# A change to a kernel

A Trainium2 kernel in raw Bass. Each change is traced through the code before it is run; then its result is given, and at the end why.

## The inputs

From the reference program:

~~~python
D_MODEL = 2048
BATCH = 1
SEQ = 256
DEPTH = 1
ATT_HEADS = 16
ATT_KV_HEADS = 2
ATT_HEAD_DIM = 64
ATT_WIDTH = ATT_HEADS * ATT_HEAD_DIM
ATT_KV_WIDTH = ATT_KV_HEADS * ATT_HEAD_DIM
WINDOW = 128
ATT_BLOCK = 128
ROPE_DIM = ATT_HEAD_DIM // 4
ROPE_THETA = 500000.0
M_HEADS = 4
M_QK_DIM = 128
M_V_DIM = 256
M_QK_WIDTH = M_HEADS * M_QK_DIM
M_WIDTH = M_HEADS * M_V_DIM
M_CHUNK = 64
CONV_WIDTH = 4
D_FF = 5632
NORM_EPS = 1e-6
NEG_INF = -1e30
N_MOD = 9
PROJ_SIZES = (ATT_WIDTH, ATT_KV_WIDTH, ATT_KV_WIDTH,
              2 * M_QK_WIDTH, M_WIDTH,
              M_HEADS, M_HEADS, M_WIDTH,
              2 * D_MODEL)
PROJ_OUT = sum(PROJ_SIZES)
kernel_name = "hybrid_swa_mlstm_macaron_adaln"
_drawn_inputs = setup_inputs
def setup_inputs(seed: int = 0) -> dict:
    key = jax.random.key(seed)
    ks = jax.random.split(key, 24)
    f32 = jnp.float32
    D = D_MODEL
    def nrm(k, shape, scale):
        return jax.random.normal(k, shape, f32) * scale
    x = nrm(ks[0], (BATCH, SEQ, D), 1.0)
    c = nrm(ks[1], (BATCH, D), 1.0)
    offset = jax.random.randint(ks[2], (BATCH, 1), 0, 4096, dtype=jnp.int32)
    positions = (offset + jnp.arange(SEQ, dtype=jnp.int32)[None, :]).astype(jnp.int32)
    return {
        'x': x,
        'c': c,
        'positions': positions,
        'w_ada': nrm(ks[3], (DEPTH, D, N_MOD * D), 0.5 * D ** -0.5),
        'b_ada': nrm(ks[4], (DEPTH, N_MOD * D), 0.02),
        'norm1_g': 1.0 + nrm(ks[5], (DEPTH, D), 0.02),
        'ffn1_w_in': nrm(ks[6], (DEPTH, D, 2 * D_FF), D ** -0.5),
        'ffn1_w_out': nrm(ks[7], (DEPTH, D_FF, D), D_FF ** -0.5),
        'norm2_g': 1.0 + nrm(ks[8], (DEPTH, D), 0.02),
        'w_in': nrm(ks[9], (DEPTH, D, PROJ_OUT), D ** -0.5),
        'conv_w': nrm(ks[10], (DEPTH, CONV_WIDTH, 2 * M_QK_WIDTH), CONV_WIDTH ** -0.5),
        'conv_b': nrm(ks[11], (DEPTH, 2 * M_QK_WIDTH), 0.02),
        'b_igate': nrm(ks[12], (DEPTH, M_HEADS), 0.1),
        'b_fgate': jnp.linspace(3.0, 6.0, M_HEADS, dtype=f32)[None, :] + nrm(ks[13], (DEPTH, M_HEADS), 0.1),
        'sinks': nrm(ks[14], (DEPTH, ATT_HEADS), 1.0),
        'mlstm_norm_g': 1.0 + nrm(ks[15], (DEPTH, M_WIDTH), 0.02),
        'w_att_up': nrm(ks[16], (DEPTH, ATT_WIDTH, D), ATT_WIDTH ** -0.5),
        'w_mlstm_up': nrm(ks[17], (DEPTH, M_WIDTH, D), M_WIDTH ** -0.5),
        'w_out': nrm(ks[18], (DEPTH, D, D), D ** -0.5),
        'norm3_g': 1.0 + nrm(ks[19], (DEPTH, D), 0.02),
        'ffn2_w_in': nrm(ks[20], (DEPTH, D, 2 * D_FF), D ** -0.5),
        'ffn2_w_out': nrm(ks[21], (DEPTH, D_FF, D), D_FF ** -0.5),
        'final_g': 1.0 + nrm(ks[22], (D,), 0.02),
    }
def setup_inputs(seed=0):
    import zlib
    import numpy as np
    out = dict(_drawn_inputs(seed))
    spreads = {}
    factors = {'b_ada': 3.692,
     'norm1_g': 8.0,
     'norm2_g': 8.0,
     'conv_b': 200.0,
     'b_igate': 200.0,
     'sinks': 64.0,
     'mlstm_norm_g': 173.365,
     'norm3_g': 24.266,
     'final_g': 22.374,
     'conv_w': 4.383}
    for name, (base, spread) in spreads.items():
        noise = np.random.default_rng([zlib.crc32(name.encode()), seed]).standard_normal(out[name].shape)
        drawn = base * np.exp(spread * noise) if base else spread * noise
        out[name] = __import__('jax').numpy.asarray(drawn.astype(out[name].dtype))
    for name, factor in factors.items():
        out[name] = (out[name] * factor).astype(out[name].dtype)
    return out
~~~

## The kernel

This version passes the check below. Parts that the changes do not touch are left out, as marked.

~~~python
from contextlib import ExitStack
import numpy as np
import concourse.bass as bass
from concourse import mybir
F32 = mybir.dt.float32
F32R = mybir.dt.float32r
I32 = mybir.dt.int32
ALU = mybir.AluOpType
ACT = mybir.ActivationFunctionType
AX = mybir.AxisListType
P = 128
NC = 512
# ... lines 13 to 23 left out
GROUPS = 6
STAGES = [(0, ((0,), (1,))), (1, ((0, 1),)), (2, ((0, 1),)),
          (2, ((2,), (3,))), (1, ((2, 3),)), (0, ((2, 3),)),
          (0, ((4,), (5, 6))), (1, ((4, 5, 6),)), (2, ((4, 5, 6),)),
          (2, ((7,), (8, 9), (10, 11))), (1, ((7, 8, 9, 10, 11),)), (0, ((7, 8, 9, 10, 11),))]
# ... lines 29 to 37 left out
        self.n, self.c0, self.a0, self.b0, self.nat0 = n, c0, a0, b0, nat0
        self.per = per if isinstance(per, tuple) else (per,) * n
    def at(self, i):
        return self.c0 + sum(self.per[:i])
def build(nc, x, x_t, c, cols, positions, w_ada, w_first, ffn1_w_in, ffn1_w_out, w_proj, w_rest, w_gates,
          b_igate, b_fgate, sinks, w_att_up, w_mlstm_up, w_out, ffn2_w_in, ffn2_w_out, final_g, out, MQK2, CONV):
    T, D = x.shape[0] * x.shape[1], x.shape[2]
    TT = T // P
    KD = D // P
# ... lines 47 to 71 left out
    plan = {}
    total = [0, 0, 0, 0]
    def plan_phase(name, iters, chunks, a, b, nat=0):
        plan[name] = Phase(iters, chunks, *total)
# ... lines 76 to 91 left out
    SH1, SC1, GT1, SH2, SC2, GT2, SH3, SC3, GT3 = range(9)
    HALF_ROWS = [(GT1, q) for q in range(4)] + [(m, half) for m in (SH2, SC2, GT2, SH3, SC3, GT3) for half in (0, 1)]
    ROWS_OUT = (GT1, GT2, GT3)
    ROW_TILES = [8 if m == GT1 else 16 for m, _ in HALF_ROWS]
    TILES = [(row, sub) for row in range(len(HALF_ROWS)) for sub in range(ROW_TILES[row])]
    def tile_col(t):
        row, sub = TILES[t]
        m, part_ = HALF_ROWS[row]
        return m * KD + part_ * (ROW_TILES[row] // 2) + sub // 2, sub % 2
    n_tiles = {}
    def ada_plan(name, counts):
# ... lines 103 to 113 stand in the diff
    ada_plan("gates", [0, 1, 0, 0, 1, 1, 1, 0] + [0, 1, 1, 0, 1, 1, 1, 0] * 2 + [0, 1, 0, 0, 1, 1, 0, 0])
    tiles_at = {}
    t = 0
    for cidx in sorted(n_tiles):
# ... lines 118 to 123 left out
    for cidx in sorted(tiles_at):
        for t in tiles_at[cidx]:
            load_at.setdefault(cidx + (AHEAD if t in gates_tiles else 0), []).append(t)
    ring_of = {}
    for ring in (gates_tiles, [t for t in range(len(TILES)) if t not in gates_tiles]):
# ... lines 129 to 140 stand in the diff
        return [b for _, b in first_blocks()[2 * u:2 * u + 2]]
    def stage_of(u):
        return [s for s, _ in first_blocks()[2 * u:2 * u + 2]][0]
    NEW = {kt: next(u for u in range(N_UNITS) if kt in [b[0] for b in unit_blocks(u)]) for kt in range(12)}
# ... lines 145 to 181 stand in the diff
    BY_ACT = [plan["ffn1_in1"].nat0 + i for i in range(1, PARTS[1])] + [plan[name].nat0 + i for name, n in (("ffn1_in2", PARTS[2] - 1), ("up", 3),
                                                  ("ffn2_in0", PARTS[0]), ("ffn2_in1", PARTS[1]), ("ffn2_in2", PARTS[2] - 1))
# ... lines 184 to 196 left out
    with ExitStack() as ctx:
        def sb(name, shape, dt=F32):
            return ctx.enter_context(nc.sbuf_tensor(name, shape, dt))
        def psum(name, shape):
            return ctx.enter_context(nc.psum_tensor(name, shape, F32))
        def sem(name):
            return ctx.enter_context(nc.semaphore(name))
        h = sb("h", [P, TT, D])
        with nc.sbuf_tensor("raw", [P, RING, 4, NC], F32) as raw:
# ... lines 206 to 209 left out
        with nc.sbuf_tensor("n_t", [P, KD, T], F32) as n_t:
# ... lines 211 to 213 left out
        with ExitStack() as inner:
            hid_hi = inner.enter_context(nc.sbuf_tensor("hid_hi", [P, KD, T], F32R))
            with nc.sbuf_tensor("hid_t", [P, KD, T], F32) as hid_t:
# ... lines 217 to 219 left out
            gt_row = inner.enter_context(nc.sbuf_tensor("gt_row", [P, D], F32))
            with nc.sbuf_tensor("seam_raw", [P, 4, NC], F32) as seam_raw:
                pass
            with nc.sbuf_tensor("seam_lo", [P, 4, NC], F32R) as seam_lo:
                pass
            with nc.sbuf_tensor("s_in", [P, 2, 4, 2, P], F32R) as s_in:
# ... lines 226 to 231 left out
            part = inner.enter_context(nc.sbuf_tensor("part", [P, 5, 2, TT, NC], F32))
# ... lines 233 to 244 left out
        (gate_w,), (s_new,), (s_out_lo, s_out_hi) = shared(
            [("gate_w", [P, 2, ADA_W], F32)],
            [("s_new", [P, 4, 2, P], F32)],
            [("s_out_lo", [P, 4, 2, P], F32R), ("s_out_hi", [P, 4, 2, P], F32R)])
# ... lines 249 to 255 left out
        (t23,), (rs_row,), (t23_lo,), (x_cols,), (r_row, _), (dgm_lo, dgm) = shared(
            [("t23", [P, 2, 2, NC], F32)],
            [("rs_row", [P, T], F32)],
            [("t23_lo", [P, 2, 2, NC], F32R)],
            [("x_cols", [P, 4, T], F32)],
            [("r_row", [P, MH, T], F32), ("r_pad", [P, TT, MH, P], F32)],
# ... lines 262 to 282 left out
        mod = sb("mod", [P, 9 * KD])
# ... lines 284 to 295 left out
        pa = psum("pa", [P, TT, NC])
        pb = psum("pb", [P, TT, NC])
# ... lines 298 to 311 left out
        xt0_lo = sem("xt0_lo")
# ... lines 313 to 318 stand in the diff
        s_hi_ok = sem("s_hi_ok")
# ... lines 320 to 334 left out
        s_dve = sem("s_dve")
        part_ok = sem("part_ok")
# ... lines 337 to 340 left out
        unit_used = sem("unit_used")
        ada_done = sem("ada_done")
        mod_ok = sem("mod_ok")
        pa_free = sem("pa_free")
        pb_free = sem("pb_free")
# ... lines 346 to 352 left out
        gt2_in = sem("gt2_in")
        gt3_out = sem("gt3_out")
        gt3_in = sem("gt3_in")
        h_ok = sem("h_ok")
# ... lines 357 to 430 left out
        at = 0
# ... lines 432 to 436 left out
        gate_rows = nc.dram_tensor("gate_rows", [3, D], F32, kind="Internal").ap()
# ... lines 438 to 499 left out
        def _(sp):
# ... lines 501 to 512 left out
            def store_gate(m, done):
                sp.wait_ge(mod_ok, mod_count(m))
                sp.dma_start(gate_rows[ROWS_OUT.index(m):ROWS_OUT.index(m) + 1, :].rearrange("a (k p) -> p (a k)", p=P),
                             mod[:, m * KD:(m + 1) * KD], allow_slow_non_contiguous=True).then_inc(done, 16)
            def load_gate(row, done, landed):
                sp.wait_ge(done, 16)
                sp.dma_start(gt_row[:, :], gate_rows[row:row + 1, :].broadcast_to([P, D])).then_inc(landed, 16)
            def load(ph, i, j, src, kn, w=NC):
# ... lines 521 to 530 left out
                sp.dma_start(raw_of(ph, i, j)[:, 0:kn, 0:w], src).then_inc(raw_in[slot_of(ph, i, j)], 16)
            def load_pair(f, ab):
                if f == 0:
                    sp.wait_ge(ada_done, len(TILES))
                else:
                    sp.wait_ge(x_used, PRODUCTS * (f - 1) + (B22 if ab else B21) + 1)
                sp.dma_start(pair[:, ab, :, :], fast_columns(*JOBS[f], ab)).then_inc(pair_in[ab], 16)
            def load_fast(name, i):
                f, ph = FAST[name, i], plan[name]
                plain = fast_plain(name, i)[::2]
                for b, j, half, k in plain:
# ... lines 542 to 544 left out
                    if name[5] == "i":
                        g = sum(PARTS[:int(name[-1])]) + i
                        src = w_ffn_in[2][g + (j // 3) * FB, :, k:k + 4, :]
                    else:
                        k += 4 * sum(PARTS[:int(name[-1])])
# ... lines 550 to 556 stand in the diff
            def ffn_chunk(name, i, g, pos, j):
                src = w_ffn_in[int(name[3])][g + (j // 4) * FB, :, (j % 4) * 4:(j % 4) * 4 + 4, :]
                load(plan[name], i, pos, src, 4)
            def load_x_t(piece):
                k0, k1 = XT_PIECES[piece]
                sp.dma_start(n_t[:, k0:k1, :], x_t[:, k0:k1, :]).then_inc(xt_in[piece], 16)
            sp.dma_start(c_in[:, :], c).then_inc(c_ok, 16)
            for tt in range(TT):
# ... lines 565 to 582 stand in the diff
                                load(plan[name], i, j, w_first[pos], 4)
                                load_ada(plan[name].at(i) + j)
# ... lines 585 to 588 left out
                        for j in range(8):
# ... lines 590 to 595 stand in the diff
                            if (name, i, j) == ("ffn2_in0", 0, 7):
                                store_gate(GT3, gt3_out)
                    over(sp, ng, ffn_in)
                    name = f"ffn{f}_out{p}"
                    def ffn_out(b, first, name=name, g0=g0, ng=ng):
                        if (name, b // 2) in FAST:
                            if b % 2 == 0:
                                load_fast(name, b // 2)
                            if (name, b) == ("ffn2_out2", 0):
                                sp.wait_ge(x_used, PRODUCTS * FAST["ffn2_out2", 0])
                                sp.dma_start(fin_row[:, :], final_g.rearrange("(a d) -> a d", a=1).broadcast_to([P, D]))\
# ... lines 607 to 612 stand in the diff
                            if (name, b, j) == ("ffn1_out2", 3, 3):
                                load_seam(w_proj[0, :, 0:4, :])
                    over(sp, 4, ffn_out)
                    g0 += ng
# ... lines 617 to 639 left out
            def wout(i, first):
# ... lines 641 to 651 left out
            for tt, c0, w, by in LAST_ORDER:
                done[by] += 1
                sp.wait_ge(fin_dve if by == "dve" else fin_act, done[by])
                cols = slice(c0, c0 + w)
                sp.dma_start(out_tok[:, tt, cols], scaled[:, tt, cols]).then_inc(stored, 16)
            sp.wait_ge(stored, 16 * len(LAST_ORDER))
        @block.gpsimd
        def _(pool):
# ... lines 660 to 670 left out
            for own in (0, 2 * P):
                pool.affine_select(out=mask[:, own:own + P], in_=mask[:, own:own + P], compare_op=ALU.is_ge, fill=NEG,
# ... lines 673 to 692 stand in the diff
        def m_cols(hd, qk):
# ... lines 694 to 701 left out
        def _(pe):
            def unit(ph, i, j, half, k0, n, a_hi, a_lo, bank, start, stop, w=NC, on=False, tts=(0, 1),
                     row=None, c0=0, used=True, rest=None, scale_row=None):
# ... lines 705 to 868 left out
            def out_phase(ph, kn, nat_last, norm=0):
                last = list(units(4, kn))[-TAIL.get(norm, 8):]
                for b in range(4):
                    name = next(n for n in plan if plan[n] is ph)
                    if (name, b // 2) in FAST:
                        if b % 2 == 0:
                            fast_body(name, b // 2, nat_last)
                        continue
                    bank, free, use0 = (pa, pa_free, ph.a0) if b % 2 == 0 else (pb, pb_free, ph.b0)
                    pe.wait_ge(free, use0 + b // 2)
                    if b == 0 and nat_last - 1 in OFF_PE:
                        pe.wait_ge(nat_lo, 2 * (nat_last - 1 if ph is plan["wout"] else nat_last))
                    for j, half, k0, n in units(4, kn):
                        if b == 0 and k0 <= 4 * (kn - 1) < k0 + n:
                            pe.wait_ge(nat_lo, 2 * (nat_last + 1))
                        if b == 0 and ph is plan["wout"] and k0 == 8:
                            pe.wait_ge(nat_lo, 2 * nat_last)
                        if norm == 1 and 0 < b < 3 and (j, half) == (2, 0):
                            h_turns(norm, b)
                        if norm and b == 3 and (j, half) >= last[0][:2]:
                            if (j, half) == last[0][:2]:
                                for tt in range(TT):
                                    if (norm, tt) == (3, 1):
                                        last_columns(ph, b, last)
                                        continue
                                    for j_, half_, k0_, n__ in last:
                                        if norm < 3 and (tt, j_, half_) == (0, 2, 0):
                                            h_turns(norm, b)
                                        mm = unit(ph, b, j_, half_, k0_, n__, hid_hi, hid_lo, bank, (j_, half_) == (0, 0),
                                                  k0_ + n__ == 4 * kn, tts=(tt,),
                                                  row=(norm, norm - 1) if norm < 3 and (tt, j_, half_) == (1, 3, 0) else None)
                                    if tt == 0:
                                        mm.then_inc(tt_done, 1)
                            continue
                        unit(ph, b, j, half, k0, n, hid_hi, hid_lo, bank, (j, half) == (0, 0),
                             k0 + n == 4 * kn)
                        if b == 0 and (j, half) == ((1, 1) if ph is plan["wout"] else (0, 1)) and nat_last not in OFF_PE:
                            if ph is plan["wout"]:
                                pe.wait_ge(nat_hi, 2 * nat_last)
                            transposes(nat_last)
# ... lines 909 to 930 left out
            def first_unit(ph, u):
                blocks, s = unit_blocks(u), stage_of(u)
                w_hi, w_lo, s0 = hi_of(ph, 0, u // 2, u % 2), lo_of(ph, 0, u // 2), 2 * (u % 2)
                new = [kt for kt, _, _ in blocks if NEW[kt] == u]
                def bank(m):
                    _, g, ab = blocks[m]
                    return ((pa, pb), (px, pq))[set_of(g)][ab]
                places = [(m, tt, slice(tt * P, (tt + 1) * P)) for m in (0, 1) for tt in range(TT)]
                pe.wait_ge(hi_done, u + 1)
                if new:
                    pe.wait_ge(xt0_hi, max(new) + 1)
# ... lines 942 to 948 stand in the diff
                    pe.wait_ge(xt0_lo, max(new) + 1)
                for m, tt, tok in places:
                    pe.matmul(bank(m)[:, tt, :], act_lo[:, blocks[m][0], tok], w_hi[:, m, 0:NC],
# ... lines 952 to 956 left out
                mm.then_inc(unit_used, 1)
            def first_body(ph):
# ... lines 959 to 965 left out
                pe.wait_ge(s_dve, 2)
                keep_busy(8)
                for u in range(N_UNITS):
                    first_unit(ph, u)
            def partial_body(ph, i, g):
# ... lines 971 to 977 stand in the diff
                    if n_ in (0, 2) and g > 0:
                        pe.wait_ge(bank_ok, seed_at(g, n_ // 2))
                    if g == 0 and n_ < 2:
                        pe.wait_ge(xt0_lo, kt + 2)
                    unit(ph, i, j, half, kt, n, act_hi, act_lo, (pa, pb)[n_ // 2], False, n_ % 2 == 1, on=True)
# ... lines 983 to 1149 left out
        def _(act):
# ... lines 1151 to 1232 left out
            def fast_body(name, i, nat_last=0):
# ... lines 1234 to 1236 left out
                last = len(plain)
                for n_, (b, j, half, k0) in enumerate(plain):
# ... lines 1239 to 1260 left out
                    if inner and i == ph.n - 1 and n_ == 8:
                        s_casts(name.replace("in", "out"))
# ... lines 1263 to 1269 stand in the diff
                    ins = act.activation(buf_b[:, tt, :], h[:, tt, b * NC:(b + 1) * NC], ACT.Square,
                                         accum_out=ss4[:, tt, b:b + 1])
                ins.then_inc(ss_ok, 1)
# ... lines 1273 to 1283 left out
            def out_phase(ph, kn, nat_last, sq=None, norm=0):
                name = next(n for n in plan if plan[n] is ph)
                for b in range(4):
                    if (name, b // 2) in FAST:
                        if b % 2 == 0:
                            fast_body(name, b // 2, nat_last)
# ... lines 1290 to 1295 stand in the diff
                            move_blocks(nat_last - 1, kn - 2, range(3 * n_ + 4, 3 * n_ + 7))
                            if n_ == 3:
                                nat_evac_at(nat_last - 1, kn - 2)
                        if b == 0 and n_ in (4, 5) and nat_last in BY_ACT:
                            move_blocks(nat_last, kn - 1, range(8 * n_ - 32, 8 * n_ - 24))
                        if b == 0 and n_ in (2, 3) and nat_last in BY_BOTH:
                            last_moves(nat_last, kn - 1, (2 * n_ - 4, 2 * n_ - 3))
                        if b == 0 and n_ == (4 if nat_last in BY_BOTH else 5):
                            nat_evac_at(nat_last, kn - 1)
                        if b > 0 and n_ == 5 and sq is not None:
                            squares(sq + b, b - 1)
                        if b == 3 and n_ == 3 and norm:
                            root_table()
                        if 0 < b < 3 and n_ == 7 and norm == 1:
                            h_evac(norm, 2 * b - 2)
                            h_evac(norm, 2 * b - 1)
                        if norm == 2 and (b, n_) in ((2, 6), (3, 5)):
                            h_evac(norm, 2 * b - 4)
                            h_evac(norm, 2 * b - 3)
# ... lines 1315 to 1328 left out
            def half_root(n, tt):
                act.wait_ge(h_half, n) if tt == 0 else act.wait_ge(h_ok, H_BLOCKS[n] + 4)
                sq = act.activation(buf_b[:, tt, :], h[:, tt, 3 * NC:], ACT.Square, accum_out=ss4[:, tt, 3:4])
# ... lines 1332 to 1355 left out
            def final_scale(tt):
                act.wait_ge(fin_r, tt + 1)
                act.wait_ge(fin_g, 3)
                for t, c0, w, by in LAST_ORDER:
                    if t == tt and by == "act":
                        part_ = scaled[:, tt, c0:c0 + w]
                        act.activation(part_, part_, ACT.Identity, scale=st[:, 6, tt:tt + 1]).then_inc(fin_act, 1)
            def norm(n, sh, n_):
# ... lines 1364 to 1380 left out
            def first_body(ph):
                def first_hi(kt):
# ... lines 1383 to 1431 stand in the diff
                        nat_evac_at(nb - 2, i - 2)
                    if n_ == 3 and g == 0:
                        set_aside()
# ... lines 1435 to 1440 stand in the diff
                    nat_evac_at(nb - 1, i - 1)
            def rows_load(k):
                if k == 0:
                    act.dma_start(pos_i[:, :], positions.rearrange("a (t p) -> (a p) t", p=P),
                                  allow_slow_non_contiguous=True).then_inc(rows_in, 16)
                if k == 1:
                    act.dma_start(sink_row[:, :], sinks.broadcast_to([P, HQ])).then_inc(rows_in, 16)
                if k == 2:
                    act.dma_start(gb_row[:, 0, :], b_igate.broadcast_to([P, MH])).then_inc(rows_in, 16)
                if k == 3:
                    act.dma_start(gb_row[:, 1, :], b_fgate.broadcast_to([P, MH])).then_inc(rows_in, 16)
            def silu(k):
                def run(i):
                    act.wait_ge(unit_used, 2 * k.at(i) + k.per[i])
                    if k.nat0 + i > 0:
                        act.wait_ge(nat_ok, k.nat0 + i)
                    if k.nat0 + i - 1 in BY_ACT:
                        act.wait_ge(nat_tr, 2 * (k.nat0 + i))
                    act.activation(buf_a[:, :, :], pa[:, :, :], ACT.Silu).then_inc(pa_free, 1)
# ... lines 1460 to 1465 left out
            def ffn(f, mid):
                for p, ng in enumerate(PARTS):
                    ph = plan[f"ffn{f}_in{p}"]
                    for i in range(ng):
# ... lines 1470 to 1479 left out
                        if (f, p, i) == (1, 2, 2):
# ... lines 1481 to 1487 stand in the diff
            act.activation(warm[:, :], zero[:, :], ACT.Silu)
# ... lines 1489 to 1498 left out
            def evac(ph, bank, free, after, dst, func, c0):
                def run(i):
                    act.wait_ge(consts, 2)
                    act.wait_ge(unit_used, 2 * (ph.at(i)) + after)
                    act.activation(dst[:, :, bass.ds(i * (2 * NC) + c0, NC)], bank[:, :, :], func)\
                        .then_inc(free, 1)
# ... lines 1505 to 1622 left out
            def up(i, first):
                for n_, (j, half, k0, n) in enumerate(units(4, 4)):
# ... lines 1625 to 1633 left out
                    if n_ == (5 if first else 3):
                        if first:
                            act.wait_ge(pa_free, gp.a0 + 4)
                            act.wait_ge(pb_free, gp.b0 + 4)
# ... lines 1638 to 1640 left out
                    if not first and n_ >= 6:
                        move_blocks(ph.nat0 + i - 1, i - 1, range(2 * n_ - 12, 2 * n_ - 10))
                    if i > 1 and n_ < 6:
                        move_blocks(ph.nat0 + i - 2, i - 2, range(2 * n_ + 4, 2 * n_ + 6))
# ... lines 1645 to 1651 stand in the diff
            final_scale(0)
            last_root()
        @block.vector
        def _(dve):
# ... lines 1656 to 1660 left out
            def split(ph, i, j, half, n, w=NC):
                u = 2 * (ph.at(i) + j) + half
                dve.wait_ge(hi_done, u + 1)
                s = slice(2 * half, 2 * half + n)
# ... lines 1665 to 1672 stand in the diff
                for t in tiles_at.get(cidx, ()):
# ... lines 1674 to 1677 left out
                    dve.scalar_tensor_tensor(out=wt, in0=wt, scalar=1.0, in1=cond_row[:, half * ADA_W:(half + 1) * ADA_W],
                                             op0=ALU.mult, op1=ALU.mult, accum_out=macc[:, half, col:col + 1])\
# ... lines 1680 to 1686 stand in the diff
                wt = start_home(k)
                dve.scalar_tensor_tensor(out=wt, in0=wt, scalar=1.0, in1=cond_row[:, :], op0=ALU.mult, op1=ALU.mult,
                                         accum_out=macc[:, 0, m * KD + kt:m * KD + kt + 1]).then_inc(s_dve, 1)
            def start_mod(kt):
                sc, sh = (slice(m * KD + kt, m * KD + kt + 1) for m in (SC1, SH1))
                dve.wait_ge(s_dve, 2 * kt + 2)
# ... lines 1693 to 1708 left out
            def norm_t(n, piece):
# ... lines 1710 to 1714 left out
                row = pr[:, tok].unsqueeze(1).broadcast_to([P, 2, len(tts) * P])
# ... lines 1716 to 1902 left out
            def ffn_in(name, ng, mid):
                ph = plan[name]
                def body(i, first):
# ... lines 1906 to 1911 left out
                    for n_, (j, half, k0, n) in enumerate(units(8, 4)):
# ... lines 1913 to 1917 left out
                        nb = ph.nat0 + i - 1
                        if not first and nb in BY_ACT and n_ == 3:
                            turn_square(nb)
                        if not first and nb in BY_DVE and 4 <= n_ < 12:
# ... lines 1922 to 1927 stand in the diff
                            angles()
                        if (name, i) == ("ffn2_in0", 0) and n_ > 8:
                            first_sums(n_)
                over(dve, ng, body)
# ... lines 1932 to 1942 left out
            def partial_body(ph, i, mid, last):
                nb = ph.nat0 + i
                for n_ in range(4):
# ... lines 1946 to 1952 left out
                    if n_ % 2 == 1:
# ... lines 1954 to 1968 stand in the diff
                use = (ph.a0 if b % 2 == 0 else ph.b0) + b // 2 + 1
                dve.wait_ge(free, use)
                hs = h[:, :, b * NC:(b + 1) * NC]
                dve.tensor_tensor(hs, hs, buf_a[:, :, :], ALU.add).then_inc(h_ok, 1)
            def last_gated(n, ph, gate, tt):
                if tt == 0:
# ... lines 1975 to 1981 stand in the diff
                    link(ins)
                else:
                    ins.then_inc(pb_free, 1)
            def last_added(n, ph, tt):
                if tt == 1:
                    dve.wait_ge(pb_free, ph.b0 + 2)
                hs = h[:, tt, 3 * NC:]
                dve.tensor_tensor(hs, hs, buf_a[:, tt, :], ALU.add).then_inc((h_half, h_ok)[tt], 1)
# ... lines 1990 to 2016 left out
            def final_scale(tt):
# ... lines 2018 to 2020 left out
                for t, c0, w, by in LAST_ORDER:
                    part_ = scaled[:, tt, c0:c0 + w]
# ... lines 2023 to 2078 left out
            def out_phase(name, kn, nat_last, hid_tail, gate):
                ph = plan[name]
                for b in range(4):
                    if (name, b // 2) in FAST:
                        if b % 2 == 0:
                            fast_body(name, b // 2, nat_last=nat_last, hid_tail=hid_tail)
                        continue
                    for n_, (j, half, k0, n) in enumerate(units(4, kn)):
                        if (b, n_) == (0, 2) and nat_last in BY_BOTH:
                            hid_tail()
                            last_square(nat_last)
                        split(ph, b, j, half, n)
                        if b == 0 and n_ == (1 if name == "ffn1_out0" else 3) and nat_last not in BY_BOTH:
                            hid_tail()
                        if b == 0 and n_ in (2, 3) and nat_last in BY_BOTH:
                            last_blocks(kn - 1, (2 * n_ - 4, 2 * n_ - 3))
                        if b == 0 and n_ == 3 and nat_last in BY_ACT:
                            turn_square(nat_last)
# ... lines 2097 to 2103 stand in the diff
                        if name == "wout" and b in (1, 2) and n_ > 3:
                            if n_ == 4:
                                dve.wait_ge(h_ok, H_BLOCKS[2] + b)
                            turn_h(b - 1, (2 * n_ - 8, 2 * n_ - 7))
                        if name == "wout" and b in (2, 3) and n_ < 4:
                            turn_h(b - 2, (2 * n_ + 8, 2 * n_ + 9))
                        if (b, n_) == (1, 1) and name == "ffn1_out2":
                            gains(SC2, "g2")
                        if (b, n_) == (1, 1) and name == "wout":
                            gains(SC3, "g3")
                        if n_ == 4 and b == 0 and name == "wout":
                            nat_evac(nat_last - 1, kn - 2)
                        if b == 0 and n_ == (4 if nat_last in BY_BOTH else 5):
                            nat_evac(nat_last, kn - 1)
# ... lines 2118 to 2124 stand in the diff
                dve.tensor_scalar(st[:, 1, :], ss4[:, :, 0:1].rearrange("p t a -> p (t a)"), 1.0 / D, EPS, ALU.mult, ALU.add)\
                    .then_inc(rt_ok, 1)
# ... lines 2127 to 2473 left out
        _, k, n = w.shape
# ... lines 2475 to 2506 left out
~~~

## The check

Each version is built for the chip and then run in the instruction-level simulator with its race detector on. The run must end, and the outputs must be finite and agree with the reference within bounds. A version can fail by a data race, a semaphore race, a deadlock, NaN or inf, wrong values, a read of memory that it has not written, or a refusal by the build. The simulator fills memory that was never written with NaN and refuses most reads of bytes that still belong to an earlier tile.

## Change 1, to the kernel above

~~~diff
--- before.py
+++ after.py
@@ -103,11 +103,11 @@
         for j, n in enumerate(counts):
             n_tiles[plan[name].c0 + j] = n
     ada_plan("ffn1_in0", [1, 1, 1, 1, 1, 1, 2, 2])
-    ada_plan("ffn1_out0", [2] * 11 + [1, 1, 1, 1, 0])
+    ada_plan("ffn1_out0", [2] * 14 + [1, 1])
     ada_plan("ffn1_in1", [1, 2] * 2 + [2, 1, 2, 1, 2, 1, 2, 2] * 2)
     ada_plan("ffn1_out1", [2, 1, 2, 1] * 3 + [2, 2, 2, 2])
-    ada_plan("ffn1_in2", [2, 1] * 10 + [2] * 4)
-    ada_plan("ffn1_out2", [1] * 3 + [1, 1, 2] + [1] * 8 + [0] * 2)
+    ada_plan("ffn1_in2", [2, 1] * 12)
+    ada_plan("ffn1_out2", [0] * 2 + [1] + [1, 1, 2] + [1] * 8 + [0] * 2)
     ada_plan("proj", [0] * 4 + [1, 2, 2] * 4 + [1, 1, 2] * 4 + [2] + [0] * 3)
     ada_plan("up", [0, 0, 2, 2] + [1] * 12)
     ada_plan("wout", [0, 0, 1, 1] + [1] * 4 + [0] * 8)
@@ -129,12 +129,12 @@
         size = 2 if ring is gates_tiles else ADA_RING
         for k, t in enumerate(ring):
             ring_of[t] = (ring is gates_tiles, k % size, k // size, ring[k - size] if k >= size else None)
-    MODS = [(GT1, q) for q in range(4)] + [(m, 1) for m in (SH2, SC2, GT2, SH3, SC3, GT3)]
+    MODS = [(GT1, 3)] + [(m, 1) for m in (SH2, SC2, GT2, SH3, SC3, GT3)]
     def mod_after(t):
         row, sub = TILES[t]
         return HALF_ROWS[row] if sub == ROW_TILES[row] - 1 and HALF_ROWS[row] in MODS else None
-    def mod_count(m, part_=1):
-        return MODS.index((m, part_)) + 1
+    def mod_count(m):
+        return [k for k, _ in MODS].index(m) + 1
     S_RING = 6
     N_UNITS = 2 * N_FIRST
     def unit_blocks(u):
@@ -145,37 +145,48 @@
     NEW.update({kt: N_UNITS + (kt - 12) // 2 for kt in LEFT})
     def tile_unit(k):
         return (0, 0, 1, 2)[k] if k < 4 else 3 + round(2.2 * (k - 4))
+    def load_before(k):
+        return k // 2 if k < 4 else tile_unit(k) // 2 + 1
     def hi_unit(kt):
         return min(NEW[kt], tile_unit(2 * kt + 1) + (0 if kt < 2 else 4), N_UNITS - 2)
     def lo_unit(kt):
         return min(NEW[kt], hi_unit(kt) + 1)
     XT_PIECES = ((0, 2), (2, 4), (4, 8), (8, 16))
     SWITCHES = [s for s in range(len(STAGES) - 1) if STAGES[s][0] != STAGES[s + 1][0]]
-    FRESH = sum(STAGES[s + 1][1][0][0] == 0 for s in SWITCHES)
-    SLOT = {0: 4, 1: 2, 2: 3, 3: 0}
-    HOMES, free_slot = [], 1
-    for s in SWITCHES[FRESH:]:
-        (out_a, out_b), (in_a, in_b) = ((2 * STAGES[k][0], 2 * STAGES[k][0] + 1) for k in (s, s + 1))
-        HOMES.append(((free_slot, SLOT[in_a]), (SLOT[in_a], SLOT[in_b])))
-        SLOT[out_a], SLOT[out_b], free_slot = free_slot, SLOT[in_a], SLOT[in_b]
-    SLOT[1] = free_slot
-    assert [SLOT[g] for g in range(1, GROUPS)] == [0, 1, 2, 3, 4]
+    def last_use(s, g, ab):
+        return max(u for u in range(N_UNITS) if stage_of(u) == s and (g, ab) in [b[1:] for b in unit_blocks(u)])
+    MOVES, slot, free_slots, read_at, seeds = [], {}, list(range(GROUPS - 1)), {}, 0
+    for s in SWITCHES:
+        for k in (0, 1):
+            g, new = 2 * STAGES[s][0] + k, 2 * STAGES[s + 1][0] + k
+            slot[g] = free_slots.pop(0)
+            seeded = STAGES[s + 1][1][0][0] > 0
+            for ab in (0, 1):
+                MOVES.append((last_use(s, g, ab), s, g, ab, slot[g], slot[new] if seeded else None, read_at.get(slot[g], 0)))
+                seeds += seeded
+            if seeded:
+                read_at[slot[new]] = seeds
+                free_slots.append(slot[new])
+    slot[1] = free_slots[0]
+    N_SEEDS = seeds
+    PLACE = {slot[g]: g - 1 for g in range(1, GROUPS)}
+    SLOT = {g: g - 1 for g in range(1, GROUPS)}
     def set_of(g):
         return g % 2
-    def last_use(s, g, ab):
-        return max(u for u in range(N_UNITS) if stage_of(u) == s and (g, ab) in [b[1:] for b in unit_blocks(u)])
     def bank_at(s, g, ab):
-        return 4 * SWITCHES.index(s) + 2 * (g % 2) + ab + 1
-    N_BANKS = 4 * len(SWITCHES) + 2
+        k = next(k for k, m in enumerate(MOVES) if m[1] == s and m[2] % 2 == g % 2 and m[3] == ab)
+        if MOVES[k][5] is None:
+            return part_ok, k + 1
+        return bank_ok, sum(m[5] is not None for m in MOVES[:k + 1])
     def seed_at(g, ab):
-        return N_BANKS + 2 * (g - 1) + ab + 1
+        return N_SEEDS + 2 * (g - 1) + ab + 1
     PARTIAL = {"ffn1_in0": (0, 4), "ffn1_in1": (4, 2)}
     PIECES = [(g, (0,)) for g in range(4)] + [(g, (1,)) for g in range(4)] + [(g, (0, 1)) for g in range(4, 8)]
     NP = len(PIECES)
     SPARE = {"ffn1_out2": 1, "wout": 2, "ffn2_out2": 2}
     TAIL = {1: 6, 2: 4, 3: 6}
     BEHIND = ("proj", "ffn2_in0")
-    H_BLOCKS = (0, 8, 12, 24)
+    H_BLOCKS = (0, 4, 8, 20)
     LAST_ORDER = [(0, 1536, 512, "dve"), (0, 0, 512, "act"), (0, 512, 512, "act"), (0, 1024, 512, "act"),
                   (1, 0, 256, "dve"), (1, 256, 512, "dve"), (1, 768, 512, "dve"), (1, 1280, 768, "dve")]
     BY_DVE = []
@@ -313,6 +324,8 @@
         bank_ok = sem("bank_ok")
         gt1_out = sem("gt1_out")
         gt1_in = sem("gt1_in")
+        x_again = [sem(f"x_again{k}") for k in range(2)]
+        gated_sum = sem("gated_sum")
         pair_in = [sem(f"pair_in{r}") for r in range(2)]
         s_step = sem("s_step")
         s_summed = sem("s_summed")
@@ -550,7 +563,7 @@
                         src = w_ffn_out[2][b, :, k:k + 4, :]
                     load(ph, b, j, src, 4)
                     if (name, b, j) == ("ffn2_out0", 0, 1):
-                        sp.wait_ge(h_ok, 16)
+                        sp.wait_ge(h_ok, 12)
                         load_gate(2, gt3_out, gt3_in)
             def load_seam(src):
                 sp.dma_start(seam_raw[:, :, :], src).then_inc(seam_in, 16)
@@ -565,18 +578,27 @@
                 sp.dma_start(h[:, tt, :], x[:, tt, :]).then_inc(x_in[tt], 16)
             loaded = 0
             for pos in range(N_FIRST):
-                while loaded < 2 * KD and tile_unit(loaded) // 2 <= pos:
+                while loaded < 2 * KD and load_before(loaded) <= pos:
                     for piece, (k0, _) in enumerate(XT_PIECES):
                         if 2 * k0 == loaded:
                             load_x_t(piece)
                     load_start(loaded)
                     loaded += 1
                 load(plan["first"], 0, pos, w_first[pos], 4)
+            def load_x_again(b):
+                sp.wait_ge(s_dve, 2 * KD)
+                if b > 1:
+                    sp.wait_ge(gated_sum, 2 * b - 2)
+                sp.dma_start(gate_w[:, b % 2, :].rearrange("p (t n) -> p t n", t=TT), x[:, :, b * NC:(b + 1) * NC])\
+                    .then_inc(x_again[b % 2], 16)
             def load_ffn(f):
                 g0 = 0
                 for p, ng in enumerate(PARTS):
                     name = f"ffn{f}_in{p}"
                     def ffn_in(i, first, name=name, g0=g0):
+                        if name == "ffn1_in2" and i == 0:
+                            for k in (0, 1):
+                                load_x_again(k)
                         if name in PARTIAL and i < PARTIAL[name][1]:
                             for j in range(plan[name].per[i]):
                                 pos = N_FIRST + 2 * (PARTIAL[name][0] + i) + j
@@ -590,6 +612,10 @@
                             if not at_seam(plan[name], i, j):
                                 ffn_chunk(name, i, i + g0, j, j)
                             load_ada(plan[name].at(i) + j)
+                            if name == "ffn1_in2" and (i, j) in ((1, 4), (1, 7)):
+                                load_x_again(2 + (j == 7))
+                            if (name, i, j) == ("ffn1_in1", 3, 3):
+                                store_gate(GT1, gt1_out)
                             if (name, i, j) == ("ffn2_in0", 0, 4):
                                 load_pair(0, 0)
                                 load_pair(0, 1)
@@ -607,6 +633,8 @@
                                     .then_inc(fin_in, 16)
                             return
                         for j in range(4):
+                            if (name, b, j) == ("ffn1_out1", 1, 0):
+                                load_gate(0, gt1_out, gt1_in)
                             src = w_ffn_out[f][b, :, g0 * 4 + j * ng:g0 * 4 + (j + 1) * ng, :]
                             load(plan[name], b, j, src, ng)
                             load_ada(plan[name].c0 + 4 * b + j)
@@ -673,20 +701,6 @@
                                    base=0, pattern=[[-1, P]], channel_multiplier=1)
             pool.affine_select(out=mask[:, P:2 * P], in_=mask[:, P:2 * P], compare_op=ALU.is_ge, fill=NEG,
                                base=-1, pattern=[[1, P]], channel_multiplier=-1).then_inc(consts, 1)
-            def gate_quarter(q):
-                cols_ = slice(q * NC, (q + 1) * NC)
-                pool.wait_ge(mod_ok, mod_count(GT1, q))
-                pool.dma_start(gate_rows[0:1, cols_].rearrange("a (k p) -> p (a k)", p=P),
-                               mod[:, GT1 * KD + 4 * q:GT1 * KD + 4 * q + 4], allow_slow_non_contiguous=True)\
-                    .then_inc(gt1_out, 16)
-                pool.wait_ge(gt1_out, 16 * (q + 1))
-                if q == 0:
-                    pool.wait_ge(bank_ok, seed_at(3, 1))
-                else:
-                    pool.wait_ge(gt1_in, 16 * q)
-                pool.dma_start(gt_row[:, cols_], gate_rows[0:1, cols_].broadcast_to([P, NC])).then_inc(gt1_in, 16)
-            for q in range(4):
-                gate_quarter(q)
         LAST_PAIR = HQ // 2 - 1
         def pair_out(n):
             return pm[:, 0:4 * HD] if n == LAST_PAIR else px[:, 1 - n % 2, 0:4 * HD]
@@ -942,7 +956,7 @@
                 for m, tt, tok in places:
                     kt, g, ab = blocks[m]
                     if s and tt == 0 and s - 1 in SWITCHES and kt == STAGES[s][1][0][0]:
-                        pe.wait_ge(bank_ok, bank_at(s - 1, g, ab))
+                        pe.wait_ge(*bank_at(s - 1, g, ab))
                     pe.matmul(bank(m)[:, tt, :], act_hi[:, kt, tok], w_hi[:, m, 0:NC], start=kt == 0, stop=False,
                               skip_group_check=True)
                 if new:
@@ -971,7 +985,7 @@
                 for n_, (j, half, k0, n) in enumerate(units(2, 4)):
                     kt = LEFT[k0 % 4]
                     if n_ == 2 and i > 0:
-                        pe.wait_ge(bank_ok, N_BANKS)
+                        pe.wait_ge(part_ok, len(MOVES) + 2)
                         if i > 1:
                             pe.wait_ge(nat_lo, 2 * (ph.nat0 + i - 1))
                         transposes(ph.nat0 + i - 1)
@@ -1263,7 +1277,7 @@
                     if f + 1 < len(JOBS) and n_ >= last - 4:
                         fast_cast(f + 1, n_ - last + 4)
                     if name == "ffn2_out2" and n_ == 7:
-                        squares(25, 0)
+                        squares(21, 0)
             def squares(h_blocks, b):
                 act.wait_ge(h_ok, h_blocks)
                 for tt in range(TT):
@@ -1290,6 +1304,8 @@
                         continue
                     for n_, (j, half, k0, n) in enumerate(units(4, kn)):
                         split(ph, b, j, half, n)
+                        if ph is plan["ffn1_out0"] and b > 0 and n_ == 5:
+                            keep_out(b - 1)
                         if ph is plan["ffn1_out0"] and (b, n_) == (3, 6):
                             seed(4, 0, ph.a0 + 2, pa_free)
                         if b == 0 and n_ < 4 and ph is plan["wout"]:
@@ -1383,49 +1399,47 @@
                     act.wait_ge(x_t_ok, kt + 1)
                     act.activation(act_hi[:, kt, :], n_t[:, kt, :], ACT.Identity,
                                    bias=mod[:, SH1 * KD + kt:SH1 * KD + kt + 1]).then_inc(xt0_hi, 1)
-                def keep(s, g, ab):
-                    n = SWITCHES.index(s)
+                def keep(k):
+                    last, s, g, ab, home, source, read = MOVES[k]
                     bank = ((pa, pb), (px, pq))[set_of(g)][ab]
-                    act.wait_ge(unit_used, last_use(s, g, ab) + 1)
-                    if n < FRESH:
-                        home = {0: 4, 1: 2, 2: 3, 3: 0}[g]
-                        act.copy(part[:, home, ab, :, :], bank[:, :, :]).then_inc(bank_ok, 1)
-                        return
-                    home, source = HOMES[n - FRESH][g % 2]
-                    act.wait_ge(bank_ok, 4 * n + 2 * (g % 2))
-                    act.copy(part[:, home, ab, :, :], bank[:, :, :]).then_inc(part_ok, 1)
-                    act.wait_ge(part_ok, 4 * (n - FRESH) + 2 * (g % 2) + ab + 1)
-                    act.copy(bank[:, :, :], part[:, source, ab, :, :]).then_inc(bank_ok, 1)
+                    act.wait_ge(unit_used, last + 1)
+                    if read:
+                        act.wait_ge(bank_ok, read)
+                    act.copy(part[:, PLACE[home], ab, :, :], bank[:, :, :]).then_inc(part_ok, 1)
+                    if source is not None:
+                        act.wait_ge(part_ok, k + 1)
+                        act.copy(bank[:, :, :], part[:, PLACE[source], ab, :, :]).then_inc(bank_ok, 1)
                 todo = {}
-                for s in SWITCHES:
-                    for g in (2 * STAGES[s][0], 2 * STAGES[s][0] + 1):
-                        for ab in (0, 1):
-                            todo.setdefault(last_use(s, g, ab) + 3, []).append((s, g, ab))
+                for k, move in enumerate(MOVES):
+                    todo.setdefault(move[0] + 3, []).append(k)
+                assert [k for u in sorted(todo) for k in todo[u]] == list(range(len(MOVES)))
                 for u in range(N_UNITS):
                     split(ph, 0, u // 2, u % 2, 2)
                     for kt in range(KD):
                         if hi_unit(kt) == u:
                             first_hi(kt)
-                    for job in todo.get(u, ()):
-                        keep(*job)
+                    for k in todo.get(u, ()):
+                        keep(k)
             def set_aside():
                 act.wait_ge(unit_used, N_UNITS)
-                act.wait_ge(bank_ok, 4 * len(SWITCHES))
+                if MOVES and read_at.get(slot[1]):
+                    act.wait_ge(bank_ok, read_at[slot[1]])
                 for ab, bank in enumerate((px, pq)):
-                    act.copy(part[:, SLOT[1], ab, :, :], bank[:, :, :]).then_inc(bank_ok, 1)
+                    act.copy(part[:, SLOT[1], ab, :, :], bank[:, :, :]).then_inc(part_ok, 1)
             def seed(g, ab, n, free):
                 act.wait_ge(free, n)
-                act.wait_ge(part_ok, 4 * (len(SWITCHES) - FRESH))
-                if g == 1:
-                    act.wait_ge(bank_ok, N_BANKS)
+                act.wait_ge(part_ok, len(MOVES) + 2)
                 act.copy((pa, pb)[ab][:, :, :], part[:, SLOT[g], ab, :, :]).then_inc(bank_ok, 1)
+            def keep_out(b):
+                o = plan["ffn1_out0"]
+                bank, free = (pa, pa_free) if b % 2 == 0 else (pb, pb_free)
+                act.wait_ge(unit_used, 2 * o.at(b + 1))
+                act.copy(h[:, :, b * NC:(b + 1) * NC], bank[:, :, :]).then_inc(free, 1)
             def partial_body(ph, i, g, last):
                 nb = ph.nat0 + i
                 for n_ in range(4):
                     split(ph, i, n_ // 2, n_ % 2, 2)
                     if n_ == 1 and i > 0:
-                        if g == PARTIAL["ffn1_in1"][0] + 1:
-                            act.wait_ge(h_ok, 4)
                         silu(ph)(i - 1)
                         seed(g, 0, ph.a0 + i, pa_free)
                     if n_ == 2 and i > 1:
@@ -1435,6 +1449,7 @@
                     elif n_ == 3 and i > 0:
                         seed(g, 1, nb, nat_ok)
                     elif n_ == 3:
+                        keep_out(3)
                         seed(g, 1, plan["ffn1_out0"].b0 + 2, pb_free)
                 if last:
                     silu(ph)(i)
@@ -1481,7 +1496,7 @@
                             act.wait_ge(rope_ang, 1)
                             act.activation(ang[:, 6:8, :, :], ang[:, 4:6, :, :], ACT.Sin).then_inc(trig_ok, 1)
                     name = f"ffn{f}_out{p}"
-                    out_phase(plan[name], ng, ph.nat0 + ng - 1, sq=(8 if f == 1 else 24) if p == 2 else None,
+                    out_phase(plan[name], ng, ph.nat0 + ng - 1, sq=(4 if f == 1 else 20) if p == 2 else None,
                               norm=1 if name == "ffn1_out2" else 0)
             act.dma_start(cols_in[:, :], cols).then_inc(cols_ok, 16)
             act.wait_ge(consts, 1)
@@ -1645,7 +1660,7 @@
                     if i > 1 and n_ == 7:
                         nat_evac_at(ph.nat0 + i - 2, i - 2)
             over(act, 4, up)
-            out_phase(plan["wout"], 4, ph.nat0 + 3, sq=12, norm=2)
+            out_phase(plan["wout"], 4, ph.nat0 + 3, sq=8, norm=2)
             ffn(2, lambda n_: norm(2, SH3, n_))
             root_table()
             half_root(3, 0)
@@ -1665,8 +1680,8 @@
                 dve.tensor_tensor(lo_of(ph, i, j)[:, s, 0:w], raw_of(ph, i, j)[:, s, 0:w],
                                   hi_of(ph, i, j, half)[:, 0:n, 0:w].bitcast(F32), ALU.subtract)\
                     .then_inc(lo_done, 1)
-            def mod_sum(m, part_):
-                cols_ = slice(m * KD + 4 * part_, m * KD + 4 * part_ + 4) if m == GT1 else slice(m * KD, (m + 1) * KD)
+            def mod_sum(m):
+                cols_ = slice(m * KD, (m + 1) * KD)
                 link(dve.tensor_tensor(mod[:, cols_], macc[:, 0, cols_], macc[:, 1, cols_], ALU.add))
                 dve.tensor_tensor(mod[:, cols_], mod[:, cols_], bada[:, cols_], ALU.add).then_inc(mod_ok, 1)
             def ada(cidx):
@@ -1680,7 +1695,7 @@
                         .then_inc(ada_done, 1)
                     if mod_after(t):
                         dve.wait_ge(ada_done, t + 1)
-                        mod_sum(*mod_after(t))
+                        mod_sum(mod_after(t)[0])
             def start_tile(k):
                 m, kt = (SC1, SH1)[k % 2], k // 2
                 dve.wait_ge(ada_s_in[k % S_RING], 16 * (k // S_RING + 1))
@@ -1922,6 +1937,8 @@
                             turn_blocks(nb, i - 1, (2 * n_ - 8, 2 * n_ - 7))
                         if not first and n_ == (14 if nb in OFF_PE else 11):
                             nat_evac(nb, i - 1)
+                        if name == "ffn1_in2" and i > 0 and n_ in (1, 9):
+                            regate(2 * i - 2 + n_ // 8)
                         if half == 1:
                             ada(ph.at(i) + j)
                         if (name, i, n_) == ("ffn1_in2", 1, 13):
@@ -1954,15 +1971,29 @@
                         ada(ph.at(i) + n_ // 2)
                 if last:
                     nat_evac(nb - 1, i - 1)
-            def gate_ready(gate, b):
-                if gate == 0:
-                    dve.wait_ge(gt1_in, 16 * (b + 1))
-                else:
-                    dve.wait_ge((gt2_in, gt3_in)[gate - 1], 16)
+            def gate_ready(gate):
+                dve.wait_ge((gt1_in, gt2_in, gt3_in)[gate], 16)
+            def add_plain(ph, b):
+                bank, free = (pa, pa_free) if b % 2 == 0 else (pb, pb_free)
+                dve.wait_ge(unit_used, 2 * (ph.at(b + 1)))
+                hs = h[:, :, b * NC:(b + 1) * NC]
+                dve.tensor_tensor(hs, hs, bank[:, :, :], ALU.add).then_inc(free, 1)
+            def regate(b):
+                o = plan["ffn1_out1"]
+                dve.wait_ge((pa_free, pb_free)[b % 2], (o.a0, o.b0)[b % 2] + b // 2 + 1)
+                dve.wait_ge(gt1_in, 16)
+                hs = h[:, :, b * NC:(b + 1) * NC]
+                row = gt_row[:, b * NC:(b + 1) * NC].unsqueeze(1).broadcast_to([P, TT, NC])
+                dve.scalar_tensor_tensor(out=hs, in0=hs, scalar=0.5, in1=row, op0=ALU.mult, op1=ALU.mult)\
+                    .then_inc(gated_sum, 1)
+                dve.wait_ge(gated_sum, 2 * b + 1)
+                dve.wait_ge(x_again[b % 2], 16 * (b // 2 + 1))
+                dve.tensor_tensor(hs, hs, gate_w[:, b % 2, :].rearrange("p (t n) -> p t n", t=TT), ALU.add)\
+                    .then_inc(gated_sum, 1)
             def add_out(ph, b, gate):
                 bank, free = (pa, pa_free) if b % 2 == 0 else (pb, pb_free)
                 dve.wait_ge(unit_used, 2 * (ph.at(b + 1)))
-                gate_ready(gate, b)
+                gate_ready(gate)
                 row = gt_row[:, b * NC:(b + 1) * NC].unsqueeze(1).broadcast_to([P, TT, NC])
                 dve.scalar_tensor_tensor(out=buf_a[:, :, :], in0=bank[:, :, :], scalar=1.0 if gate == 1 else 0.5,
                                          in1=row, op0=ALU.mult, op1=ALU.mult).then_inc(free, 1)
@@ -1975,7 +2006,7 @@
                     dve.wait_ge(tt_done, n)
                 else:
                     dve.wait_ge(unit_used, 2 * (ph.at(4)))
-                gate_ready(gate, 3)
+                gate_ready(gate)
                 ins = dve.scalar_tensor_tensor(out=buf_a[:, tt, :], in0=pb[:, tt, :], scalar=1.0 if gate == 1 else 0.5,
                                                in1=gt_row[:, 3 * NC:], op0=ALU.mult, op1=ALU.mult)
                 if tt == 0:
@@ -2097,7 +2128,9 @@
                         if b == 0 and n_ in (3, 4) and nat_last in BY_DVE:
                             turn_blocks(nat_last, kn - 1, range(8 * n_ - 24, 8 * n_ - 16))
                         if n_ == 3:
-                            if b > 0:
+                            if b > 0 and name == "ffn1_out1":
+                                add_plain(ph, b - 1)
+                            elif b > 0 and name != "ffn1_out0":
                                 add_out(ph, b - 1, gate)
                         if name == "ffn2_out2" and b > 0 and n_ == 6:
                             times_final(b - 1, None)
@@ -2118,7 +2151,10 @@
                         if half == 1:
                             ada(ph.c0 + 4 * b + j)
                 def tail():
-                    add_out(ph, 3, gate)
+                    if name == "ffn1_out1":
+                        add_plain(ph, 3)
+                    elif name != "ffn1_out0":
+                        add_out(ph, 3, gate)
                 return tail
             def rstd(n):
                 dve.wait_ge(ss_ok, 4)
~~~

### Trace

**Step 1. Hunks in order.**
- Tile counts of `ffn1_out0`, `ffn1_in2`, `ffn1_out2` change.
- `MODS` keeps only `(GT1, 3)` for GT1, and `mod_count(m)` loses its part.
- `load_before` is added. `HOMES`/`FRESH` become `MOVES`, `PLACE`, `read_at`, touching `part`, pa/pb/px/pq, `part_ok`, `bank_ok`.
- `H_BLOCKS` goes from (0, 8, 12, 24) to (0, 4, 8, 20).
- New semaphores are `x_again[2]` and `gated_sum`.
- SP: wait `h_ok` 16→12, `load_x_again` into `gate_w`, `store_gate(GT1)`, `load_gate(0)`. The Pool `gate_quarter` is removed.
- PE: waits use `bank_at` pairs and `part_ok`.
- ACT: `squares(21, 0)`, `keep_out` writing `h`, `keep`, `set_aside`, `seed`, and `sq` 4/20/8.
- DVE: `mod_sum(m)`, `regate`, `add_plain`, `gate_ready`, and the choice at `n_ == 3` and in `tail`.

**Step 2. Tile totals.** `ffn1_out0` goes 26→30, `ffn1_in2` 38→36, `ffn1_out2` 15→13, for a net of 0. Lengths stay 16, 24, 16. GT1 is tiles 0..31. After `ffn1_in0` (10) and `ffn1_out0` (30), 40 are done, so `mod_ok` reaches 1 before `store_gate(GT1, gt1_out)` at `ffn1_in1` (3,3). By the end of `ffn1_in2` the count is 10+30+32+26+36 = 134; SC2 ends at 96, before `gains(SC2, "g2")`. The plan holds.

**Step 3. Are the part slots a valid permutation?** Switches are s = 0, 1, 3, 4, 6, 7, 9, 10, the first two unseeded.
- First: g0→slot 0, g1→1, g2→2, g3→3.
- s=3: g4→4 (source 2), g5→2 (source 3, read 2).
- s=4: g2→3 (source 0, read 4), g3→0 (source 1, read 6).
- s=6: g0→1 (source 3), g1→3 (source 0).
- s=7: g2→0 (source 4), g3→4 (source 2).
- s=9: g4→2 (source 0), g5→0 (source 4).
- s=10: g2→4 (source 1), g3→1 (source 3). 24 seeds.

The end state is slot[1]=3, slot[2]=4, slot[3]=1, slot[4]=2, slot[5]=0, so `PLACE` is {3:0, 4:1, 1:2, 2:3, 0:4}, one to one. `set_aside` writes `SLOT[1]` = 0 = `PLACE[3]`, and waits for bank_ok 24, the last read of slot 3. Each reused home has its `read` wait, and each source differs from its home.

**Step 4. Counts of those semaphores.** `part_ok` receives 32 moves plus 2, matching `len(MOVES) + 2`. `bank_ok` receives 24, then group seeds, matching `seed_at`. An unseeded stage waits `(part_ok, k + 1)`, which follows the copy out of that bank. `first_blocks` is left out, so the order assert cannot be fully evaluated. Stage 0 has eight blocks in four units, and the earlier counts also assumed this order. No fault is shown.

**Step 5. Does `keep_out` free banks in time?** At `ffn1_out0` b=1, 2, 3 and n_=5, ACT waits `unit_used` for block b-1, whose casts are already issued, and increments `free`. PE block 2 needs pa_free for block 0, given in block 1. `seed(4, 0, ph.a0 + 2, pa_free)` at (3,6) follows `keep_out(2)` at (3,5). `keep_out(3)` stands before the pb seed in `partial_body` with i=0. No cycle appears here. The DVE's later read of `h` is reached through `free`, PE, and `unit_used`.

**Step 6. `gate_w` as the home of x.** ADA_W is half of `cond_row`, 1024, equal to TT·NC = 2·512. Chunks 0 and 1 load after `s_dve` 32, when all start tiles are consumed. Chunk 2 waits gated_sum 2, and chunk 3 waits 4. `regate` runs at i=1 (b 0, 1) and i=2 (b 2, 3), with x_again values 16, 16, 32, 32. At SP (1,7), gated_sum 4 comes from DVE n_=9, that is j=4, whose chunk was loaded before. Both instructions of `regate` are separated by `gated_sum` 2b+1. This closes.

**Step 7. The gate row.** `load_gate(0, gt1_out, gt1_in)` at `ffn1_out1` (1,0) waits 16 on the store, and `regate` waits `gt1_in` 16. The removed Pool loads had waited for `seed_at(3, 1)`; the new load comes a phase and a half later. This closes too.

**Step 8. Who raises `h_ok` now?** Printed increments are the final add of `add_out`, `.then_inc(h_ok, 1)`, and `last_added` for tt=1. Before the change, `ffn1_out0` and `ffn1_out1` each called `add_out` four times, giving 8. That matches the old `H_BLOCKS[1] = 8`, and the removed `act.wait_ge(h_ok, 4)` after the first phase. Old values continue consistently: 12 after `ffn1_out2`, 16 after `wout`, 24 before `ffn2_out2`.

After the change:
- `ffn1_out0` uses `keep_out`, which ends `.then_inc(free, 1)`; its DVE branch and tail skip `add_out`.
- `ffn1_out1` uses `add_plain`, which also ends `.then_inc(free, 1)`, four times.
- `regate` increments only `gated_sum`, twice per block.

So `h_ok` is 0 on entry to `ffn1_out2`, while the new constants assume 4.

**Step 9. Could something hidden supply the other 4?** Hidden lines are unchanged, and the old total of 8 is fully accounted for by the eight removed `add_out` calls. The new constants all drop by 4, while the calls drop by 8. Nothing in the diff adds an `h_ok` increment.

**Step 10. Trace the wait.** In ACT's `out_phase` for `ffn1_out2`, `sq=4`. At b=1, n_=5, `squares(sq + b, b - 1)` issues `act.wait_ge(h_ok, 5)`. DVE at b=1, n_=3 runs `add_out(ph, 0, gate)`, making `h_ok` 1. ACT blocks. DVE's `split` waits `hi_done`, produced by ACT, and n_=6 is not cast. PE lacks hi parts for the rest of block 1, so `unit_used` never reaches `2 * ph.at(2)`, and `add_out` for block 1 cannot pass. `h_ok` stays at 1. Even with every remaining add of this phase, it would reach 4, below 5. The Trainium skill lists an unsatisfiable set of semaphore waits among the causes of a kernel hang.

**Step 11. Remaining places.** `sp.wait_ge(h_ok, 12)` would see at most 8 after `wout`, and `squares(21, 0)` would see 17. They share the same defect but lie later.

**Step 12. Weighing.** The slot rotation, `gate_w` reuse and gate row hold on the printed lines. The `h_ok` deficit of 4 does not depend on schedule: ACT is expected to stop for ever at its first square in `ffn1_out2`, before any output is stored. The forecast is a deadlock.

Verdict before the run: it deadlocks (chance of passing: 4 in 100).

### Result

The version deadlocked.

~~~text
DeadlockException: Deadlock detected!
simulate(): machine quiescent with 52 timeline(s) still parked — deadlock:
  core 0 I-13532: parked on SemWait { wait: SyncWait { sync_type: semaphore, id: 175, ant_name: Some("h_ok"), wait_mode: sem_ge_imm, wait_value: Some(5), wait_reg: None }, receive_overhead_ns: 8 }
  core 0 I-17049: parked on SemWait { wait: SyncWait { sync_type: semaphore, id: 158, ant_name: Some("hi_done"), wait_mode: sem_ge_imm, wait_value: Some(255), wait_reg: None }, receive_overhead_ns: 7 }
[cut]
~~~

## Trying a fix

Steps 8 to 10 found it: `h_ok` 5 is `squares(sq + b, b - 1)` in `ffn1_out2`, and the parked `hi_done` 255 follows from it. The rest is cut. Letting `regate`'s final add raise `h_ok` supplies the four missing counts, including those step 11 lists.

~~~diff
--- before.py
+++ after.py
@@ -589,5 +589,5 @@
                 sp.wait_ge(s_dve, 2 * KD)
                 if b > 1:
-                    sp.wait_ge(gated_sum, 2 * b - 2)
+                    sp.wait_ge(h_ok, b - 1)
                 sp.dma_start(gate_w[:, b % 2, :].rearrange("p (t n) -> p t n", t=TT), x[:, :, b * NC:(b + 1) * NC])\
                     .then_inc(x_again[b % 2], 16)
@@ -1987,8 +1987,8 @@
                 dve.scalar_tensor_tensor(out=hs, in0=hs, scalar=0.5, in1=row, op0=ALU.mult, op1=ALU.mult)\
                     .then_inc(gated_sum, 1)
-                dve.wait_ge(gated_sum, 2 * b + 1)
+                dve.wait_ge(gated_sum, b + 1)
                 dve.wait_ge(x_again[b % 2], 16 * (b // 2 + 1))
                 dve.tensor_tensor(hs, hs, gate_w[:, b % 2, :].rearrange("p (t n) -> p t n", t=TT), ALU.add)\
-                    .then_inc(gated_sum, 1)
+                    .then_inc(h_ok, 1)
             def add_out(ph, b, gate):
                 bank, free = (pa, pa_free) if b % 2 == 0 else (pb, pb_free)
~~~

Four `regate` calls bring `h_ok` to 4 before `ffn1_out2`; later totals become 8, 12 and 20, as `H_BLOCKS` and the literals expect. `gated_sum` now counts only the products, so its wait is `b + 1`. Chunks 2 and 3 wait for `h_ok` 1 and 2, the adds that release their halves of `gate_w`. The remaining risk is a later fault that the deadlock hid, such as a reuse of `gate_w` or `gt_row` in left-out lines. Chance of passing: 77 in 100.

The patched version passed the check.

The run confirms that the counts now reach every `h_ok` wait and that the check finds no second fault; the patched version was not run on a chip. The patch cures the fault: the adds that finish `h` are counted again. It gives nothing up, since SP waits for the same adds as before. Lowering `sq`, `H_BLOCKS` and the literal counts by 4 more is the other place to mend. That the parked `hi_done` wait follows from the first is likely, as the message names no engine.

## Why change 1 failed

The rule is arithmetic from the code: a wait for at least a count never ends when the count lies above every value that the increments not ordered after it can reach. Before the change, the eight `add_out` calls of the first two output phases supplied exactly the base that the waits assumed. A chip would hang too (not run).

The trace in hindsight. The forecast was right, by the right cause. Steps 8 and 10 decided it; the message shows the predicted wait. Step 7 is false in "a phase and a half later": `seed_at(3, 1)` falls in the last group of `ffn1_in0`, and the new load stands in `ffn1_out1` block 1, so all of `ffn1_out0` and `ffn1_in1` lie between. Its conclusion stands. Three other counts agree on recount: 134 tiles, 24 seeds, `slot[1]` 3. Step 4 left the `MOVES` order open because `first_blocks` is not printed; the program reached simulation, so its assert held. Step 11's later waits, for 12 and 21, keep their values in the patched version and are reached there. Its pass also settles the `gate_w` and slot doubts, for the simulator only.

To carry over. When a change replaces calls that increment a running semaphore, count the increments left in every phase and compare each absolute wait value, including base offsets such as `sq` and `H_BLOCKS`, with the new total.
